# A change to a kernel

A Trainium2 kernel in raw Bass. Each change is traced through the code before it is run; then its result is given, and at the end why.

## The inputs

From the reference program:

~~~python
D_MODEL = 2048
BATCH = 1
SEQ = 256
DEPTH = 2
CHUNK = 64
MIX_WIDTH = D_MODEL
EPS = 1e-6
HEAD_DIM_A = 64
N_HEADS_A = (MIX_WIDTH // 2) // HEAD_DIM_A
N_KV_A = 4
GROUP_A = N_HEADS_A // N_KV_A
WINDOW = 128
WINDOW_CHUNKS = WINDOW // CHUNK
Q_BLOCK = 128
HIST = WINDOW_CHUNKS * CHUNK
KEY_SPAN = Q_BLOCK + HIST
NUM_BUCKETS = 32
MAX_DISTANCE = 128
LRU_WIDTH = MIX_WIDTH // 2
LRU_BLOCKS = 16
LRU_BLOCK_DIM = LRU_WIDTH // LRU_BLOCKS
CONV_WIDTH = 4
LRU_C = 8.0
HEAD_DIM_C = 128
N_HEADS_C = MIX_WIDTH // HEAD_DIM_C
SB_BLOCK = 128
D_FF = 4 * D_MODEL
Q_COLS = N_HEADS_A * HEAD_DIM_A
KV_COLS = N_KV_A * HEAD_DIM_A
OFF_K = Q_COLS
OFF_V = OFF_K + KV_COLS
OFF_X = OFF_V + KV_COLS
OFF_G = OFF_X + LRU_WIDTH
EVEN_IN = OFF_G + LRU_WIDTH
ODD_IN = 3 * MIX_WIDTH
N_EVEN = (DEPTH + 1) // 2
N_ODD = DEPTH // 2
kernel_name = "chunk_causal_hybrid_swa_rglru_stickbreak"
~~~

The reference program's inputs, by name, type and shape:

~~~text
x: float32 [1, 256, 2048]
rel_bias: float32 [32, 16]
norm_mix: float32 [2, 2048]
even_w_in: float32 [1, 2048, 3584]
even_conv_w: float32 [1, 4, 1024]
even_conv_b: float32 [1, 1024]
even_gate_a_w: float32 [1, 16, 64, 64]
even_gate_a_b: float32 [1, 1024]
even_gate_x_w: float32 [1, 16, 64, 64]
even_gate_x_b: float32 [1, 1024]
even_lru_lambda: float32 [1, 1024]
even_sinks: float32 [1, 16]
even_w_out: float32 [1, 2048, 2048]
odd_w_in: float32 [1, 2048, 6144]
odd_w_out: float32 [1, 2048, 2048]
norm_mlp: float32 [2, 2048]
w_up: float32 [2, 2048, 8192]
w_down: float32 [2, 8192, 2048]
final_norm: float32 [2048]
~~~

## The kernel

This version passes the check below. Parts that the changes do not touch are left out, as marked.

~~~python
import math
from contextlib import ExitStack
import numpy as np
import concourse.bass as bass
from concourse import mybir
F32 = mybir.dt.float32
F32R = mybir.dt.float32r
BF16 = mybir.dt.bfloat16
ALU = mybir.AluOpType
ACT = mybir.ActivationFunctionType
AX_X = mybir.AxisListType.X
P = 128
EPS = 1e-6
NEG = -1e30
LRU_C = 8.0
KT = 16
GC = 256
SUB_KT = 4
MIX = 14 * 1024 + 520
# ... lines 20 to 26 stand in the diff
LRU_SIGMOID = (33, 38, 44, 51)
LRU_TANH = (34, 39, 46, 52)
LRU_SQRT = (35, 39, 46, 53)
LRU_SCAN = (36, 39, 47, 53)
LRU_OUT = (45, 51, 54, 56)
LRU_OUT_LO = 2
LRU_LAMBDA = 12
def bucket_ranges(rels, num_buckets=32, max_distance=128):
# ... lines 35 to 37 left out
    for at, rel in enumerate(rels):
# ... lines 39 to 53 left out
def build(nc, x, rel_bias, norm_mix, even_w_in, even_conv_w, even_conv_b, even_gate_a_w, even_gate_a_b,
          even_gate_x_w, even_gate_x_b, even_lru_lambda, even_sinks, even_w_out, odd_w_in, odd_w_out,
          norm_mlp, w_up, w_down, final_norm, out):
    _, S, D = x.shape
    TB = S // P
    NF = D // P
    DFF = w_up.shape[2]
    CHUNKS = DFF // D
    NB, HA = rel_bias.shape
# ... lines 63 to 66 left out
    w_even_in, w_even_out = even_w_in[0], even_w_out[0]
    w_odd_in, w_odd_out = odd_w_in[0], odd_w_out[0]
    EVEN_IN_COLS = [2 * 512, 0, 512, 3 * 512, 4 * 512, 5 * 512, 6 * 512]
# ... lines 70 to 76 left out
    Q_END = Q_MLP1 + 8 * CHUNKS
    ctx = ExitStack()
    with ctx:
        def sb(name, shape, dt=F32):
            return ctx.enter_context(nc.sbuf_tensor(name, shape, dt))
        def sem(name):
            return ctx.enter_context(nc.semaphore(name))
        raw = sb("raw", [P, RAW_SLOTS, SUB_KT, GC])
        w_split = sb("w_split", [P, SPLIT_SLOTS, 2, SUB_KT, GC], F32R)
        w_hi, w_lo = w_split[:, :, 0], w_split[:, :, 1]
# ... lines 87 to 95 left out
        lg = relu_sq[:, 0:6].rearrange("p (b a) s -> p b (a s)", a=2)
        ssq = sb("ssq", [P, S])
        sq_part = sb("sq_part", [P, TB, 4])
        sq_tok = sb("sq_tok", [P, TB])
        std = sb("std", [P, S + TB])
        rstd_all = sb("rstd", [P, S + TB])
        rstd = rstd_all[:, 0:S]
        rstd_tok = rstd_all[:, S:S + TB]
        ident = sb("ident", [P, P])
# ... lines 105 to 110 left out
        psum = ctx.enter_context(nc.psum_tensor("psum", [P, 8, 512], F32))
# ... lines 112 to 126 left out
        relT, start_at = carve(at, [32])
        rel_vec, start_at = carve(start_at, [REL])
        prow, start_at = carve(start_at, [2, P])
        rel_rows, start_at = carve(start_at, [P])
# ... lines 131 to 139 left out
        smx = sb("smx", [P, 8, 8])
# ... lines 141 to 143 left out
        sp, at = carve(at, [2, 384])
# ... lines 145 to 150 left out
        y_tok, at = carve(0, [TB, D])
        g_fin, at = carve(at, [D])
        assert at <= MIX
        rel_dram = nc.dram_tensor("rel_dram", [HA, REL], F32, kind="Internal").ap()
        G_MIX, G_MLP, G_FIN = (0, 16), (32, 48), 64
        C_W, C_B, C_BA, C_BX, C_LAM = 0, 4 * NL, 5 * NL, 6 * NL, 7 * NL
        LAST_NORM = 4
# ... lines 158 to 160 left out
        lo_done = sem("lo_done")
        pe_count = sem("pe_count")
        cross_done = sem("cross_done")
        bank_free = sem("bank_free")
        relu_done = sem("relu_done")
        sq_done = sem("sq_done")
        ff_ready = sem("ff_ready")
# ... lines 168 to 181 stand in the diff
        rel_in = sem("rel_in")
        rel_zero, rel_t = sem("rel_zero"), sem("rel_t")
        rel_out = sem("rel_out")
        bias_in = [sem("bias_in0"), sem("bias_in1")]
        bias_ready = sem("bias_ready")
        out_done = sem("out_done")
        stick_const = sem("stick_const")
        const_done = sem("const_done")
        par_pe = sem("par_pe")
        par_done = sem("par_done")
        lam_act = sem("lam_act")
        dve_seq = sem("dve_seq")
        act_seq = sem("act_seq")
        pool_seq = sem("pool_seq")
        kpad_zero, kpad_done = sem("kpad_zero"), sem("kpad_done")
        v_pe = sem("v_pe")
        v_done = sem("v_done")
# ... lines 199 to 212 stand in the diff
        def order(Q):
            return LATE_ORDERS[Q] if late(Q) else range(8)
        def after_sub(Q, s, wide):
            if isinstance(s, int) and s < 0:
                return 10 * Q
# ... lines 218 to 222 left out
        def after_half(Q, tb):
            return 10 * Q + 8 + 2 * tb
# ... lines 225 to 243 left out
        def rows_512(v):
            return v.rearrange("p (t a) n -> p t (a n)", a=2)
        def load_quad(eng, Q, w, row, col, wide, places=range(8)):
            for s in places:
                slot = s % RAW_SLOTS
                if not (isinstance(Q, int) and 8 * Q + s < RAW_SLOTS):
                    eng.wait_ge(lo_done, 8 * Q + s - RAW_SLOTS + 1)
                if wide:
                    src = w[bass.ds(row + s * 2 * P, 2 * P), bass.ds(col, 2 * GC)]
                    eng.dma_start(rows_512(raw[:, slot]), src.rearrange("(t p) n -> p t n", p=P)).then_inc(raw_in[slot], 16)
                    continue
                g, kq = divmod(order(Q)[s], 4)
                src = w[bass.ds(row + kq * SUB_KT * P, SUB_KT * P), bass.ds(col + g * GC, GC)]
                eng.dma_start(raw[:, slot], src.rearrange("(t p) n -> p t n", p=P)).then_inc(raw_in[slot], 16)
        def split_hi(act, Q, s, wide=False):
            v = s + AHEAD
            slot, rs = v % SPLIT_SLOTS, v % RAW_SLOTS
            act.wait_ge(raw_in[rs], 16 * (2 * Q + v // RAW_SLOTS + 1))
            if not (isinstance(Q, int) and 8 * Q + v < SPLIT_SLOTS):
                act.wait_ge(pe_count, after_sub(Q, v - SPLIT_SLOTS, wide))
            act.activation(w_hi[:, slot], raw[:, rs], ACT.Copy).then_inc(hi_done, 1)
        def split_lo(dve, Q, s):
            v = s + AHEAD
            slot, rs = v % SPLIT_SLOTS, v % RAW_SLOTS
            dve.wait_ge(hi_done, 8 * Q + v + 1)
            dve.tensor_tensor(w_lo[:, slot], raw[:, rs], w_hi[:, slot].bitcast(F32), ALU.subtract).then_inc(lo_done, 1)
        def pe_sub(pe, Q, s, pos, op, ready, base, first, after_wide):
            g, kq = s // 4, s % 4
            slot = pos % SPLIT_SLOTS
            pe.wait_ge(lo_done, 8 * Q + pos + 1)
            if first:
                n = SUB_KT * (kq + 1)
                pe.wait_ge(ready, base + n)
            for j in range(2):
                i = 2 * g + j
                if kq == 0 and not (isinstance(Q, int) and Q == 0):
                    pe.wait_ge(bank_free, 4 * Q - 4 + (2 * j + 2 if g else 0) if after_wide else 4 * Q - 4 + i + 1)
                for kt in range(SUB_KT):
                    k = SUB_KT * kq + kt
                    hi = (psum[:, i, 0:2 * S], w_hi[:, slot, kt, j * P:(j + 1) * P], op[:, k, :])
                    lo = (psum[:, i, 0:S], w_lo[:, slot, kt, j * P:(j + 1) * P], op[:, k, 0:S])
                    for n, (o, l, r) in enumerate((hi, lo) if k % 2 == 0 else (lo, hi)):
                        ins = nc.tensor.matmul(o, l, r, start=(k == 0 and n == 0), stop=(k == KT - 1 and n == 1),
# ... lines 287 to 291 left out
        def pe_sub_wide(pe, Q, s, op, ready, base, first, after_wide):
            slot, pair = s % SPLIT_SLOTS, first % 2
            pe.wait_ge(lo_done, 8 * Q + s + 1)
            if first == 0:
                n = 2 * (s + 1)
                pe.wait_ge(ready, even_out_tiles(n) if isinstance(Q, int) and Q == Q_EVEN_OUT else base + n)
            hi, lo = rows_512(w_hi[:, slot]), rows_512(w_lo[:, slot])
            for tb in range(TB):
                acc = psum[:, 2 * pair + tb]
                if s == 0:
                    pe.wait_ge(bank_free, 4 * Q - 4 + (0 if after_wide else tb + 1))
                for kt in range(2):
                    k = 2 * s + kt
                    xh, xl = op[:, k, tb * P:(tb + 1) * P], op[:, k, S + tb * P:S + (tb + 1) * P]
                    nc.tensor.matmul(acc, xh, hi[:, kt], start=(k == 0), stop=False)
                    nc.tensor.matmul(acc, xh, lo[:, kt], start=False, stop=False)
                    ins = nc.tensor.matmul(acc, xl, hi[:, kt], start=False, stop=(k == KT - 1))
                if s == 7:
                    ins.then_inc(pe_count, 1 + tb)
            if s < 7:
                ins.then_inc(pe_count, 1)
# ... lines 313 to 328 left out
        def turn_pair(pe, bank, k):
            for j in range(2):
                for tb in range(TB):
                    ins = nc.tensor.transpose(psum[:, bank, j * S + tb * P:j * S + (tb + 1) * P],
                                              h[:, tb, (k + j) * P:(k + j + 1) * P], ident[:])
            ins.then_inc(tr_pe, 1)
        def turn_act(act, nrm, bank, k):
            act.wait_ge(tr_pe, 8 * nrm + k // 2 + 1)
            for j in range(2):
                g = norm_cols[nrm] + k + j
                act.activation(hg_op[:, k + j, 0:S], psum[:, bank, j * S:(j + 1) * S], ACT.Copy,
                               scale=pcol[:, 0, g:g + 1]).then_inc(tr_hi, 1)
        def turn_dve(dve, nrm, bank, k):
            dve.wait_ge(tr_hi, KT * nrm + k + 2)
            for j in range(2):
                g = norm_cols[nrm] + k + j
                dve.scalar_tensor_tensor(hg_op[:, k + j, S:2 * S], psum[:, bank, j * S:(j + 1) * S], pcol[:, 0, g:g + 1],
                                         hg_op[:, k + j, 0:S].bitcast(F32), ALU.mult, ALU.subtract).then_inc(hg_ready, 1)
        def turn_hook(nrm, n, Q):
            first = 0 if n == 3 else 1
            def hook(which, eng, s):
# ... lines 350 to 356 left out
        def square_act(act, nrm, n, tb):
            if nrm + n + tb:
                act.wait_ge(sq_done_tok, 8 * nrm + 2 * n + tb)
            act.activation(sq_out, h[:, tb, 4 * P * n:4 * P * (n + 1)], ACT.Square,
                           accum_out=sq_part[:, tb, n:n + 1]).then_inc(sq_done_tok, 1)
        def residual(which, eng, Q, n, nrm):
            cols = bass.ds(4 * P * n, 4 * P)
            for tb in range(TB):
                if which == "dve":
                    eng.wait_ge(pe_count, after_half(Q, tb))
                    eng.tensor_tensor(h[:, tb, cols], h[:, tb, cols], psum[:, 2 * (n % 2) + tb], ALU.add).then_inc(bank_free, 2)
                elif nrm is not None:
                    eng.wait_ge(bank_free, 4 * Q + 2 * tb + 2)
                    if n == 0 and tb == 0:
                        eng.wait_ge(ssq_done, nrm)
                        eng.wait_ge(bank_free, 4 * Q)
                    square_act(eng, nrm, n, tb)
        def hidden(which, eng, Q, W, g, U, n0):
# ... lines 375 to 383 left out
            for i in (2 * g, 2 * g + 1):
                eng.wait_ge(bank_free, 4 * Q + i + 1)
                eng.scalar_tensor_tensor(relu[:, i], total[:, i], 0.0, rstd, ALU.max, ALU.mult).then_inc(relu_done, 1)
# ... lines 387 to 391 left out
        def projected(which, eng, Q, W, g, dst, scale):
# ... lines 393 to 396 left out
            for i in (2 * g, 2 * g + 1):
                eng.wait_ge(bank_free, 4 * Q + i + 1)
                eng.scalar_tensor_tensor(dst(i), total[:, i], scale, rstd, ALU.mult, ALU.mult).then_inc(proj_done, 1)
        def projected_wide(which, eng, Q, o):
            tb = 0 if which == "act" else 1
            v, acc, r = v_tok[:, tb, 4 * P * o:4 * P * (o + 1)], psum[:, 2 * (o % 2) + tb], rstd_tok[:, tb:tb + 1]
            eng.wait_ge(pe_count, after_half(Q, tb))
            eng.wait_ge(rstd_done, 2 + 1)
            if which == "act":
                eng.activation(v, acc, ACT.Copy, scale=r).then_inc(v_done, 1)
            else:
                eng.wait_ge(v_done, o + 1)
                eng.tensor_scalar(v, acc, r, None, ALU.mult).then_inc(bank_free, 4)
        def quad_pe(pe, Q, op, ready, base, after_wide, hook=None):
            for place, s in enumerate(order(Q)):
                pe_sub(pe, Q, s, place, op, ready, base, s < 4, after_wide)
                if hook:
                    hook("pe", pe, place)
        def quad_pe_wide(pe, Q, op, ready, base, nth, after_wide, hook=None):
            for s in range(8):
# ... lines 417 to 422 stand in the diff
                (split_hi if which == "act" else split_lo)(eng, Q, s)
                for g in range(2):
                    if s == places[g]:
                        leave(which, eng, g)
                if hook:
                    hook(which, eng, s)
        def quad_split_wide(which, eng, Q, leave, hook=None, until=8):
            for s in range(8):
                if s < until:
                    if which == "act":
                        split_hi(eng, Q, s, True)
                    else:
                        split_lo(eng, Q, s)
# ... lines 436 to 439 left out
        def norm_sum(dve, n):
            dve.wait_ge(sq_done_tok, 8 * (n + 1))
# ... lines 442 to 444 left out
            for tb in range(TB):
                ins = dve.tensor_scalar(ssq[:, tb * P:(tb + 1) * P], ident[:], sq_tok[:, tb:tb + 1], None, ALU.mult)
            ins.then_inc(ssq_done, 1)
        def norm(which, eng, n):
            if which == "pe":
                eng.wait_ge(ssq_done, n + 1)
                eng.wait_ge(hg_ready, KT * n + 12)
                nc.tensor.matmul(psum[:, 4, 0:S], ones[:], ssq[:], start=True, stop=True)
                for tb in range(TB):
                    ins = nc.tensor.matmul(psum[:, 4, S + tb:S + tb + 1], ssq[:, tb * P:(tb + 1) * P], ones[:, 0:1],
                                           start=True, stop=True)
                ins.then_inc(norm_pe, 1)
            elif which == "dve":
                eng.wait_ge(norm_pe, n + 1)
                eng.tensor_scalar(std[:], psum[:, 4, 0:S + TB], 1.0 / D, EPS, ALU.mult, ALU.add).then_inc(var_done, 1)
                eng.wait_ge(std_done, n + 1)
                eng.reciprocal(rstd_all[:], std[:]).then_inc(rstd_done, 1)
                eng.wait_ge(rstd_done, n + 1)
            elif which == "act":
                eng.wait_ge(var_done, n + 1)
                eng.activation(std[:], std[:], ACT.Sqrt).then_inc(std_done, 1)
        def norm_hook(n):
            place = 5 if n == 0 else 3
            def hook(which, eng, s):
# ... lines 469 to 472 left out
            return hook
        seq = {"act": 0, "dve": 0, "pool": 0}
        seq_sem = {"act": act_seq, "dve": dve_seq, "pool": pool_seq}
        def link(which, eng, *instructions):
            for ins in instructions:
# ... lines 478 to 489 stand in the diff
            sp.dma_start(sinks[:], even_sinks[0].partition_broadcast(P)).then_inc(sink_in, 16)
        def start_act_loads(act):
            act.dma_start(prow[32:64, 0], norm_mlp.rearrange("l (t p) -> (l t) p", p=P)).then_inc(norm_in, 16)
            act.dma_start(prow[64:80, 0], final_norm.rearrange("(t p) -> t p", p=P)).then_inc(norm_in, 16)
            act.wait_ge(rel_zero, 1)
            act.dma_start(rel_rows[0:NB, 0:HA], rel_bias).then_inc(rel_in, 16)
        def start_pool(pool):
            pool.memset(ident[:], 0.0).then_inc(pool_seq, 1)
# ... lines 498 to 500 left out
            pool.affine_select(out=ident[:], in_=ident[:], compare_op=ALU.not_equal, fill=1.0, base=0,
                               pattern=[[-1, P]], channel_multiplier=1).then_inc(const_done, 1)
            pool.affine_select(out=zmask[:], in_=zmask[:], compare_op=ALU.is_ge, fill=0.0, base=0,
                               pattern=[[-1, P]], channel_multiplier=1).then_inc(const_done, 1)
            pool.wait_ge(const_done, CONSTS - 1)
            pool.tensor_copy(ident_b[:], ident[:]).then_inc(const_done, 1)
            pool.wait_ge(rel_t, 1)
            for b, r0, r1 in RANGES:
                pool.tensor_copy(rel_vec[0:HA, r0:r1], relT[0:HA, b:b + 1].to_broadcast([HA, r1 - r0])).then_inc(pool_seq, 1)
            pool.wait_ge(pool_seq, 2 + len(RANGES))
            pool.dma_start(rel_dram, rel_vec[0:HA]).then_inc(rel_out, 16)
# ... lines 512 to 522 left out
        def stick_const_pool(pool):
            pool.wait_ge(ff_ready, KT)
# ... lines 525 to 527 left out
            pool.affine_select(out=ntri, in_=ntri, compare_op=ALU.is_ge, fill=0.0, base=0,
                               pattern=[[-1, P]], channel_multiplier=1).then_inc(stick_const, 1)
        def bias_pool(pool, g):
            if g >= 2:
                pool.wait_ge(swa_lg, 3 * (g - 1))
            pool.wait_ge(rel_out, 16)
            src = bass.AP(rel_dram.tensor, rel_dram.offset + 4 * g * REL, [[1, P], [REL, 4], [1, 2 * P]])
# ... lines 535 to 546 stand in the diff
        def start_pe(pe):
# ... lines 548 to 564 stand in the diff
            x_act_square(act, m)
        def x_dve_lo(dve, m):
            turn_dve(dve, 0, 4 + m % 4, 2 * m)
# ... lines 568 to 575 stand in the diff
            x_act_pair(act, 2)
            x_act_pair(act, 3)
            split_hi(act, 0, 2 - AHEAD)
        def start_dve(dve):
# ... lines 580 to 591 stand in the diff
            split_lo(dve, 0, 2 - AHEAD)
        def lru_par_pe(pe):
            pe.wait_ge(lru_in, 16 * 5)
            pe.wait_ge(hg_ready, KT)
            nc.tensor.transpose(psum[:, 5, 0:8 * NL], prow[0:8 * NL, 1], ident[0:8 * NL, 0:8 * NL]).then_inc(par_pe, 1)
        def lru_par_dve(dve):
            dve.wait_ge(par_pe, 3)
            dve.tensor_copy(pcol[:, 1, 0:8 * NL], psum[:, 5, 0:8 * NL]).then_inc(par_done, 1)
        def lambda_act(act):
            act.wait_ge(par_done, 2)
            act.preload_act_table_set("natural_log_exp_and_others")
            link("act", act, act.activation(lam[:, 0], pcol[:, 1, C_LAM:C_LAM + NL], ACT.Abs))
            link("act", act, act.activation(lam[:, 1], lam[:, 0], ACT.Exp, scale=-1.0))
            act.activation(lam[:, 2], lam[:, 1], ACT.Ln, bias=1.0).then_inc(lam_act, 1)
        def lambda_dve(dve):
# ... lines 607 to 609 left out
            dve.tensor_scalar(half_c, lam[:, 3], LRU_C / 2, None, ALU.mult).then_inc(lam_act, 1)
            dve.tensor_scalar(minus_c, lam[:, 3], -LRU_C, None, ALU.mult).then_inc(lam_act, 1)
        half_c, minus_c = lam[:, 0], lam[:, 1]
        stages = {w: {} for w in ("pe", "act", "dve")}
        def at_key(which, key, fn, *a):
            stages[which].setdefault(key, []).append((fn, a))
        def stage_hook(first_quad, base, Q):
            def hook(which, eng, s):
# ... lines 618 to 620 left out
        def kpad_act(act):
            act.wait_ge(proj_done, 2)
            act.wait_ge(kpad_zero, 2)
            for e in range(2):
                for half in range(2):
                    act.activation(k_pad[64 * half:64 * half + 64, e::2, half, :], kv_t[64 * e:64 * e + 64, 0:2, :],
                                   ACT.Copy).then_inc(kpad_done, 1)
        def v_pe_stage(pe):
            pe.wait_ge(proj_done, 4)
            for m in range(2):
                for tb in range(TB):
                    ins = nc.tensor.transpose(psum[:, 4, tb * 256 + m * P:tb * 256 + (m + 1) * P],
                                              kv_t[:, 2 + m, tb * P:(tb + 1) * P], ident[:])
            ins.then_inc(v_pe, 1)
        def vdup_act(act):
            act.wait_ge(v_pe, 1)
            for c in (0, 64):
                act.activation(vdup.rearrange("p t g c -> p (t g) c")[:, :, c:c + 64],
                               psum[:, 4].rearrange("p (x d) -> p x d", d=64), ACT.Copy).then_inc(vdup_done, 1)
        def before(keys, key):
            return sum(k < key for k in keys)
        def swa_qk_pe(pe, g):
# ... lines 643 to 654 left out
            for c in range(4):
                ins = nc.tensor.matmul(psum[:, 5 + c // 2, (c % 2) * S:(c % 2 + 1) * S], q_t[:, g % 2, c // 2, P:2 * P],
                                       k_pad[:, g, c % 2, :], start=True, stop=True)
            ins.then_inc(swa_qk, 1)
        SHAPES = ((4, P), (2, S), (2, S))
        def part(v, n):
            return v.rearrange("p (c s) -> p c s", c=SHAPES[n][0])
        def swa_bias_dve(dve, g):
# ... lines 663 to 667 left out
            for n, src in enumerate((b[:, :, 0:P], b[:, 0:2, :], b[:, 2:4, :])):
                dve.tensor_tensor(part(lg[:, n], n), part(psum[:, 4 + n], n), src, ALU.add).then_inc(swa_lg, 1)
        def swa_max_dve(dve, g):
            for n, (c0, c1) in enumerate(((0, 4), (4, 6), (6, 8))):
                dve.wait_ge(swa_lg, 3 * g + n + 1)
                ins = dve.tensor_reduce(smx[:, 0, c0:c1], part(lg[:, n], n), AX_X, ALU.max)
                if n < 2:
                    ins.then_inc(dve_seq, 1)
# ... lines 676 to 682 left out
            link("dve", dve, dve.tensor_tensor(rows(1), rows(0), sink, ALU.max))
            link("dve", dve, dve.tensor_scalar(smx[:, 2], smx[:, 1], -1.0, None, ALU.mult))
            dve.tensor_tensor(rows(3), rows(2), sink, ALU.add).then_inc(swa_soft, 1)
        def swa_exp_act(act, g, n):
            act.wait_ge(swa_soft, g + 1)
            for c in range(SHAPES[n][0]):
                p = part(lg[:, n], n)[:, c]
                at = (0, 4, 6)[n] + c
                act.activation(p, p, ACT.Exp, bias=smx[:, 2, at:at + 1],
                               accum_out=smx[:, 4, at:at + 1]).then_inc(swa_exp, 1)
            if n == 2:
                act.activation(smx[:, 5], smx[:, 3], ACT.Exp).then_inc(swa_exp, 1)
        def swa_norm_dve(dve, g):
# ... lines 696 to 711 stand in the diff
                pe.wait_ge(lru_act, 4 * before(LRU_GATES, key))
            for c in range(4):
                nc.tensor.transpose(psum[:, 7, c * P:(c + 1) * P], lg[:, 0, c * P:(c + 1) * P], ident[:])
            for blk in range(2):
                for c in range(4):
                    a = (c % 2) * S + blk * P
                    ins = nc.tensor.transpose(psum[:, 4 + blk, c * P:(c + 1) * P], lg[:, 1 + c // 2, a:a + P], ident[:])
            ins.then_inc(swa_tr, 1)
        def swa_trcopy_act(act, g):
            act.wait_ge(swa_tr, g + 1)
            for n, bank in enumerate((7, 4, 5)):
                act.activation(prob_t[:, n], psum[:, bank], ACT.Copy).then_inc(swa_pt, 1)
# ... lines 724 to 728 left out
        def swa_views(g, half):
            ph = slice(64 * half, 64 * half + 64)
            src = psum[ph, 6:8].rearrange("p b (m e q) -> p e m b q", m=2, e=2)[:, half]
            hi = ff_op[ph, 2 * g:2 * g + 2, 0:S].rearrange("p m (b q) -> p m b q", b=2)
            lo = ff_op[ph, 2 * g:2 * g + 2, S:2 * S].rearrange("p m (b q) -> p m b q", b=2)
            return src, hi, lo
        def swa_out_act(act, g):
            act.wait_ge(swa_av, g + 1)
            for half in range(2):
                src, hi, _ = swa_views(g, half)
                act.activation(hi, src, ACT.Copy).then_inc(swa_hi, 1)
        def swa_out_dve(dve, g):
            dve.wait_ge(swa_hi, 2 * (g + 1))
            for half in range(2):
                src, hi, lo = swa_views(g, half)
                dve.tensor_tensor(lo, src, hi.bitcast(F32), ALU.subtract).then_inc(ff_ready, 1)
        def lru_conv_dve(dve, m, taps):
# ... lines 746 to 751 left out
            for w in taps:
                if w < 3:
                    dve.wait_ge(lru_tap, 6 * m + 2 * (3 - w))
                for t in range(2):
                    ct = 2 * m + t
                    cw = pcol[:, 1, C_W + NL * w + ct:C_W + NL * w + ct + 1]
                    src, acc = xpad[:, t, w:w + S], xc[:, m % 2, t]
                    if w == 3:
                        ins = dve.tensor_scalar(acc, src, cw, pcol[:, 1, C_B + ct:C_B + ct + 1], ALU.mult, ALU.add)
                    else:
                        ins = dve.scalar_tensor_tensor(acc, src, cw, acc, ALU.mult, ALU.add)
                    ins.then_inc(lru_tap if w else lru_xc, 1)
        def lru_gates_pe(pe, m):
# ... lines 765 to 767 left out
            pe.wait_ge(swa_lg, 3 * before([k + SWA_BIAS for k in SWA_FIRST], key))
            pe.wait_ge(swa_pt, 3 * before([k + SWA_TRCOPY for k in SWA_FIRST], key))
            if m:
                pe.wait_ge(lru_act, 4 * m)
            for t in range(2):
                for n in range(2):
                    ins = nc.tensor.matmul(psum[:, 4 + t, n * S:(n + 1) * S], gate_w[:, n, 2 * m + t], xc[:, m % 2, t],
                                           start=True, stop=True)
                ins.then_inc(lru_gate, 1)
# ... lines 777 to 788 left out
        def lru_tanh_act(act, m):
            for t in range(2):
                ct = 2 * m + t
                act.wait_ge(lru_act, 4 * m + 2 * t + 2)
                act.activation(g_s[:, t], gr[:, t], ACT.Tanh, scale=half_c[:, ct:ct + 1]).then_inc(lru_tanh, 1)
                act.activation(g_a[:, t], gr[:, t], ACT.Exp, scale=minus_c[:, ct:ct + 1]).then_inc(lru_a, 1)
        def lru_sqrt_act(act, m):
            act.wait_ge(lru_tanh, 2 * (m + 1))
            act.activation(g_s, g_s, ACT.Sqrt).then_inc(lru_sqrt, 1)
        def lru_in_pool(pool, m):
            pool.wait_ge(bias_ready, 8)
            pool.wait_ge(lru_act, 4 * (m + 1))
            pool.tensor_tensor(gi, gi, xc[:, m % 2], ALU.mult).then_inc(lru_gx, 1)
        def lru_scan_dve(dve, m):
# ... lines 803 to 807 left out
            for t in range(2):
                dve.tensor_tensor_scan(hs[:, 2 * m + t], g_a[:, t], g_s[:, t], 0.0, ALU.mult, ALU.add).then_inc(lru_hs, 1)
# ... lines 810 to 814 left out
        def lru_hi_act(act, m):
            act.wait_ge(lru_y, m + 1)
            n = NL + 2 * m
            act.activation(ff_op[:, n:n + 2, 0:S], gl, ACT.Copy).then_inc(lru_yhi, 1)
        def lru_out_dve(dve, m):
            dve.wait_ge(lru_gelu, m + 1)
            dve.wait_ge(lru_hs, 2 * (m + 1))
            dve.tensor_tensor(gl, gl, hs[:, 2 * m:2 * m + 2], ALU.mult).then_inc(lru_y, 1)
# ... lines 823 to 825 left out
                n = NL + 2 * m + t
                dve.tensor_tensor(ff_op[:, n, S:2 * S], gl[:, t], ff_op[:, n, 0:S].bitcast(F32),
                                  ALU.subtract).then_inc(ff_ready, 1)
        for m, k in ((4, 0), (5, 0), (6, 1), (7, 1)):
            at_key("pe", k, x_pe_pair, m)
# ... lines 831 to 838 stand in the diff
        at_key("pe", 10, v_pe_stage)
        at_key("act", 11, vdup_act)
        for g, k in enumerate(SWA_FIRST):
            at_key("pe", k, swa_qk_pe, g)
            at_key("dve", k + SWA_BIAS, swa_bias_dve, g)
            at_key("dve", k + SWA_MAX, swa_max_dve, g)
            for n in range(3):
                at_key("act", k + SWA_EXP[n], swa_exp_act, g, n)
            at_key("dve", k + SWA_NORM, swa_norm_dve, g)
            at_key("pe", k + SWA_TR, swa_tr_pe, g)
            at_key("act", k + SWA_TRCOPY, swa_trcopy_act, g)
            at_key("pe", k + SWA_AV, swa_av_pe, g)
            at_key("act", k + SWA_OUT, swa_out_act, g)
# ... lines 852 to 865 left out
        def even_in_leave(Q):
            q = Q - Q_EVEN_IN
            def leave(which, eng, g):
                scale = 1.0
# ... lines 870 to 872 left out
                elif q <= 2:
                    scale = 64 ** -0.5
# ... lines 875 to 913 left out
        def softplus_dve(dve, n):
            dve.wait_ge(sb_ln, n + 1)
            s = sp[:, n % 2]
            dve.scalar_tensor_tensor(s, psum[:, 4 + n % 2, 0:384], 0.0, s, ALU.max, ALU.add).then_inc(sb_sp, 1)
# ... lines 918 to 940 left out
        def out_act(act, n):
            act.wait_ge(sb_av, n + 1)
            act.activation(ff_op[:, n, 0:S], psum[:, 6 + n % 2, 0:S], ACT.Copy).then_inc(sb_hi, 1)
# ... lines 944 to 953 left out
        def odd_in_leave(Q):
            o = Q - Q_ODD_IN
            def leave(which, eng, g=None):
                scale = 1.0
# ... lines 958 to 963 left out
                else:
                    scale = P ** -0.5
# ... lines 966 to 971 left out
        def both(*hooks):
            def hook(which, eng, s):
                for f in hooks:
                    f(which, eng, s)
            return hook
        def run_quad(which, eng, Q, w, row, col, op, ready, base, leave, hook=None, after_wide=False):
            if which == "sp":
                load_quad(eng, Q, w, row, col, False, range(RAW_SLOTS, 8) if isinstance(Q, int) and Q == 0 else range(8))
            elif which == "pe":
                quad_pe(eng, Q, op, ready, base, after_wide, hook)
            else:
                quad_split(which, eng, Q, leave, hook)
        def run_quad_wide(which, eng, Q, w, row, col, op, ready, base, leave, nth, hook=None, after_wide=True, until=8):
# ... lines 985 to 991 stand in the diff
            for n, col in enumerate(cols):
                hook = stage_hook(Q0, key0, Q0 + n)
                if n == 0:
                    hook = both(norm_hook(nrm), hook)
                if n == 0 and nrm:
                    hook = both(turn_hook(nrm, 3, Q0 - 1), hook)
                if n < wide:
                    run_quad_wide(which, eng, Q0 + n, w, 0, col, hg_op, hg_ready, KT * nrm, leave_of(Q0 + n), n, hook)
                else:
                    run_quad(which, eng, Q0 + n, w, 0, col, hg_op, hg_ready, KT * nrm, leave_of(Q0 + n), hook,
                             wide > 0 and n == wide)
        def mixer_out(which, eng, w, Q0, base, nrm, first_quad, key0):
            for n in range(4):
                hook = stage_hook(first_quad, key0, Q0 + n)
                if n:
                    hook = both(hook, turn_hook(nrm, n - 1, Q0 + n - 1))
                def leave(which, eng, n=n):
                    residual(which, eng, Q0 + n, n, nrm)
                run_quad_wide(which, eng, Q0 + n, w, 0, 512 * n, ff_op, ff_ready, base, leave, n, hook, n > 0)
        def mlp(which, eng, layer, Q0, W0, A0, nrm):
            wu, wd = w_up[layer], w_down[layer]
            U0 = 4 * CHUNKS * layer
            last_layer = nrm + 1 == LAST_NORM
            def up(c, g, hook=None, after_wide=False):
                Q = Q0 + 8 * c + g
                run_quad(which, eng, Q, wu, 0, D * c + 512 * g, hg_op, hg_ready, KT * nrm,
                         lambda which, eng, grp: hidden(which, eng, Q, W0 + 4 * c + g, grp, U0 + 4 * c + g, 4 * g),
                         hook, after_wide)
# ... lines 1020 to 1026 stand in the diff
            for n in range(4):
                down(0, n)
            with eng.Fori(1, CHUNKS - 1) as c:
                up(c, 0, None, True)
                with eng.Fori(1, 4) as g:
                    up(c, g)
# ... lines 1033 to 1038 left out
            for n in range(4):
                if last_layer:
                    down(c, n, nrm + 1, end_hook, 8 - AHEAD if n == 3 else 8)
                else:
                    down(c, n, nrm + 1, turn_hook(nrm + 1, n - 1, Q0 + 8 * c + 4 + n - 1) if n else None)
        def program(which, eng):
            mixer_in(which, eng, w_even_in, Q_EVEN_IN, EVEN_IN_COLS, even_in_leave, 0, 0, 0)
            mixer_out(which, eng, w_even_out, Q_EVEN_OUT, A_EVEN, 1, Q_EVEN_IN, 0)
            mlp(which, eng, 0, Q_MLP0, W_MLP0, A_MLP0, 1)
            mixer_in(which, eng, w_odd_in, Q_ODD_IN, ODD_IN_COLS, odd_in_leave, 2, ODD, 4)
            mixer_out(which, eng, w_odd_out, Q_ODD_OUT, A_ODD, 3, Q_ODD_IN, ODD)
# ... lines 1050 to 1056 stand in the diff
        def gain_pool(pool):
            pool.wait_ge(ff_ready, A_MLP1)
            pool.dma_start(g_fin, final_norm.partition_broadcast(P)).then_inc(g_in, 16)
# ... lines 1060 to 1105 stand in the diff
            start_sync(sp)
            program("sp", sp)
            end_sync(sp)
        @block.gpsimd
        def _(pool):
# ... lines 1111 to 1156 left out
~~~

## The check

Each version is built for the chip and then run in the instruction-level simulator with its race detector on. The run must end, and the outputs must be finite and agree with the reference within bounds. A version can fail by a data race, a semaphore race, a deadlock, NaN or inf, wrong values, a read of memory that it has not written, or a refusal by the build. The simulator fills memory that was never written with NaN and refuses most reads of bytes that still belong to an earlier tile.

## Change 1, to the kernel above

~~~diff
--- before.py
+++ after.py
@@ -20,7 +20,7 @@
 AHEAD = 3
 RAW_SLOTS = 4
 SPLIT_SLOTS = 4
-SWA_FIRST = (12, 22, 33, 45)
+SWA_FIRST = (13, 23, 33, 45)
 SWA_BIAS, SWA_MAX, SWA_EXP, SWA_NORM, SWA_TR, SWA_TRCOPY, SWA_AV, SWA_OUT = 1, 1, (3, 4, 6), 6, 8, 8, 9, 9
 LRU_CONV = ((29, 29), (33, 33), (37, 38), (42, 42))
 LRU_GATES = (32, 36, 44, 50)
@@ -168,14 +168,14 @@
         ssq_done = sem("ssq_done")
         sq_done_tok = sem("sq_done_tok")
         tr_pe, tr_hi = sem("tr_pe"), sem("tr_hi")
-        g_in, fin_mul, fin_last = sem("g_in"), sem("fin_mul"), sem("fin_last")
+        g_in, fin_mul = sem("g_in"), sem("fin_mul")
         hg_ready = sem("hg_ready")
         norm_pe = sem("norm_pe")
         var_done = sem("var_done")
         std_done = sem("std_done")
         rstd_done = sem("rstd_done")
         proj_done = sem("proj_done")
-        x_in = [sem(f"x_in{i}") for i in range(4)]
+        x_in = [sem(f"x_in{i}") for i in range(5)]
         norm_in, lru_in = sem("norm_in"), sem("lru_in")
         gate_in = sem("gate_in")
         sink_in = sem("sink_in")
@@ -199,14 +199,14 @@
         vdup_done = sem("vdup_done")
         swa_qk, swa_soft, swa_exp, swa_r, swa_p = sem("swa_qk"), sem("swa_soft"), sem("swa_exp"), sem("swa_r"), sem("swa_p")
         swa_tr, swa_pt, swa_av, swa_hi = sem("swa_tr"), sem("swa_pt"), sem("swa_av"), sem("swa_hi")
-        swa_lg = sem("swa_lg")
+        swa_lg, swa_p_last = sem("swa_lg"), sem("swa_p_last")
         lru_xc, lru_gate, lru_act, lru_tanh, lru_a, lru_sqrt, lru_gx = (
             sem("lru_xc"), sem("lru_gate"), sem("lru_act"), sem("lru_tanh"), sem("lru_a"), sem("lru_sqrt"), sem("lru_gx"))
         lru_tap = sem("lru_tap")
         lru_hs, lru_gelu, lru_y, lru_yhi = sem("lru_hs"), sem("lru_gelu"), sem("lru_y"), sem("lru_yhi")
         sb_z, sb_ln, sb_sp, sb_cum, sb_w = sem("sb_z"), sem("sb_ln"), sem("sb_sp"), sem("sb_cum"), sem("sb_w")
         sb_av, sb_hi = sem("sb_av"), sem("sb_hi")
-        y_done = [sem("y_done0"), sem("y_done1")]
+        y_done, y_act = [sem("y_done0"), sem("y_done1")], sem("y_act")
         LATE_ORDERS = {Q_EVEN_IN: (0, 4, 1, 5, 2, 6, 3, 7)}
         def late(Q):
             return isinstance(Q, int) and Q in LATE_ORDERS
@@ -417,6 +417,22 @@
                 pe_sub_wide(pe, Q, s, op, ready, base, nth, after_wide)
                 if hook:
                     hook("pe", pe, s)
+        def quad_pe_last(pe, Q, op, ready, base):
+            for s in range(4):
+                pe_sub_wide(pe, Q, s, op, ready, base, 3, True)
+            for tb in range(TB):
+                acc = psum[:, 2 + tb]
+                for s in range(4, 8):
+                    slot = s % SPLIT_SLOTS
+                    pe.wait_ge(lo_done, 8 * Q + s + 1)
+                    hi, lo = rows_512(w_hi[:, slot]), rows_512(w_lo[:, slot])
+                    for kt in range(2):
+                        k = 2 * s + kt
+                        xh, xl = op[:, k, tb * P:(tb + 1) * P], op[:, k, S + tb * P:S + (tb + 1) * P]
+                        nc.tensor.matmul(acc, xh, hi[:, kt], start=False, stop=False)
+                        nc.tensor.matmul(acc, xh, lo[:, kt], start=False, stop=False)
+                        ins = nc.tensor.matmul(acc, xl, hi[:, kt], start=False, stop=(k == KT - 1))
+                ins.then_inc(pe_count, 4 - 2 * tb)
         def quad_split(which, eng, Q, leave, hook=None):
             places = (6, 7) if late(Q) else (4, 7)
             for s in range(8):
@@ -478,12 +494,13 @@
                 ins.then_inc(seq_sem[which], 1)
                 seq[which] += 1
             eng.wait_ge(seq_sem[which], seq[which])
+        X_COLS = ((0, 256), (256, 512), (512, 1024), (1024, 1536), (1536, D))
         def start_sync(sp):
             sp.dma_start(prow[0:32, 0], norm_mix.rearrange("l (t p) -> (l t) p", p=P)).then_inc(norm_in, 16)
-            for c in range(4):
-                cols = slice(4 * c * P, 4 * (c + 1) * P)
-                sp.dma_start(h[:, :, cols], x[0, :, cols].rearrange("(b p) d -> p b d", p=P)).then_inc(x_in[c], 16)
-                load_quad(sp, 0, w_even_in, 0, EVEN_IN_COLS[0], False, (c,))
+            for c, (a, b) in enumerate(X_COLS):
+                sp.dma_start(h[:, :, a:b], x[0, :, a:b].rearrange("(b p) d -> p b d", p=P)).then_inc(x_in[c], 16)
+                if c:
+                    load_quad(sp, 0, w_even_in, 0, EVEN_IN_COLS[0], False, (c - 1,))
             sp.dma_start(prow[C_W:C_W + 4 * NL, 1], even_conv_w[0].rearrange("w (t p) -> (w t) p", p=P)).then_inc(lru_in, 16)
             for at_row, v in ((C_B, even_conv_b), (C_BA, even_gate_a_b), (C_BX, even_gate_x_b), (C_LAM, even_lru_lambda)):
                 sp.dma_start(prow[at_row:at_row + NL, 1], v[0].rearrange("(t p) -> t p", p=P)).then_inc(lru_in, 16)
@@ -535,12 +552,12 @@
             pool.dma_start(bias[:, g % 2], src).then_inc(bias_in[g % 2], 16)
             pool.wait_ge(bias_in[g % 2], 16 * (g // 2 + 1))
             if g >= 2:
-                pool.wait_ge(swa_p, 3 * (g - 1))
+                pool.wait_ge(swa_p, 2 * (g - 1))
             pool.memset(bias[0:64, g % 2, :, 0:64], NEG).then_inc(bias_ready, 1)
             pool.memset(bias[64:128, g % 2, :, 192:256], NEG).then_inc(bias_ready, 1)
         def x_pe_pair(pe, m):
-            if m % 2 == 0:
-                pe.wait_ge(x_in[m // 2], 16)
+            if m < 2 or m % 2 == 0:
+                pe.wait_ge(x_in[m if m < 2 else 1 + m // 2], 16)
             if m >= 4:
                 pe.wait_ge(hg_ready, 2 * (m - 4) + 2)
             turn_pair(pe, 4 + m % 4, 2 * m)
@@ -548,17 +565,21 @@
             pe.wait_ge(const_done, CONSTS)
             pe.wait_ge(norm_in, 16 * 3)
             nc.tensor.transpose(psum[:, 0, 0:80], prow[0:80, 0], ident[0:80, 0:80]).then_inc(par_pe, 1)
+            x_pe_pair(pe, 0)
+            x_pe_pair(pe, 1)
             pe.wait_ge(rel_in, 16)
             nc.tensor.transpose(psum[:, 1, 0:NB], rel_rows[0:NB], ident[0:NB, 0:NB]).then_inc(par_pe, 1)
-            for m in range(4):
-                x_pe_pair(pe, m)
+            x_pe_pair(pe, 2)
+            x_pe_pair(pe, 3)
             pe.wait_ge(par_done, 1)
         def x_act_hi(act, m):
             if m == 0:
                 act.wait_ge(par_done, 1)
             turn_act(act, 0, 4 + m % 4, 2 * m)
         def x_act_square(act, m):
-            act.wait_ge(x_in[m // 2], 16)
+            act.wait_ge(x_in[1 + m // 2], 16)
+            if m < 2:
+                act.wait_ge(x_in[0], 16)
             square_act(act, 0, m // 2, m % 2)
         def x_act_pair(act, m):
             x_act_hi(act, m)
@@ -568,8 +589,8 @@
         def start_act(act):
             act.preload_act_table(ACT.Square)
             x_act_hi(act, 0)
+            x_act_hi(act, 1)
             split_hi(act, 0, 0 - AHEAD)
-            x_act_hi(act, 1)
             split_hi(act, 0, 1 - AHEAD)
             x_act_square(act, 0)
             x_act_square(act, 1)
@@ -580,12 +601,12 @@
             dve.memset(rel_rows[0:NB], 0.0).then_inc(rel_zero, 1)
             dve.wait_ge(par_pe, 1)
             dve.tensor_copy(pcol[:, 0, 0:80], psum[:, 0, 0:80]).then_inc(par_done, 1)
+            dve.wait_ge(par_done, 1)
+            x_dve_lo(dve, 0)
+            x_dve_lo(dve, 1)
+            split_lo(dve, 0, 0 - AHEAD)
             dve.wait_ge(par_pe, 2)
             dve.tensor_copy(relT[0:HA], psum[0:HA, 1, 0:NB]).then_inc(rel_t, 1)
-            dve.wait_ge(par_done, 1)
-            x_dve_lo(dve, 0)
-            split_lo(dve, 0, 0 - AHEAD)
-            x_dve_lo(dve, 1)
             split_lo(dve, 0, 1 - AHEAD)
             x_dve_lo(dve, 2)
             x_dve_lo(dve, 3)
@@ -696,16 +717,22 @@
             dve.wait_ge(swa_exp, 9 * (g + 1))
             link("dve", dve, dve.tensor_tensor(smx[:, 6], smx[:, 4], smx[:, 5], ALU.add))
             dve.reciprocal(smx[:, 7], smx[:, 6]).then_inc(swa_r, 1)
+            dve.wait_ge(swa_r, g + 1)
+            swa_scale(dve, 2, swa_p_last)
+        def swa_scale(eng, n, signal):
+            c0, c1 = ((0, 4), (4, 6), (6, 8))[n]
+            p = part(lg[:, n], n)
+            r = smx[:, 7, c0:c1].unsqueeze(2).to_broadcast([P, c1 - c0, SHAPES[n][1]])
+            eng.tensor_tensor(p, p, r, ALU.mult).then_inc(signal, 1)
         def swa_norm_pool(pool, g):
             pool.wait_ge(bias_ready, 2 * min(g + 2, 4))
             pool.wait_ge(swa_r, g + 1)
-            for n, (c0, c1) in enumerate(((0, 4), (4, 6), (6, 8))):
-                p = part(lg[:, n], n)
-                r = smx[:, 7, c0:c1].unsqueeze(2).to_broadcast([P, c1 - c0, SHAPES[n][1]])
-                pool.tensor_tensor(p, p, r, ALU.mult).then_inc(swa_p, 1)
+            swa_scale(pool, 0, swa_p)
+            swa_scale(pool, 1, swa_p)
         def swa_tr_pe(pe, g):
             key = SWA_FIRST[g] + SWA_TR
-            pe.wait_ge(swa_p, 3 * (g + 1))
+            pe.wait_ge(swa_p, 2 * (g + 1))
+            pe.wait_ge(swa_p_last, g + 1)
             if g:
                 pe.wait_ge(ff_ready, even_out_count(("swa", g - 1)))
             if before(LRU_GATES, key):
@@ -831,8 +858,8 @@
         for m in range(4, 8):
             at_key("act", m - 4, x_act_pair, m)
             at_key("dve", m - 4, x_dve_lo, m)
-        at_key("pe", 3, lru_par_pe)
-        at_key("dve", 4, lru_par_dve)
+        at_key("pe", 8, lru_par_pe)
+        at_key("dve", 9, lru_par_dve)
         at_key("act", 9, kpad_act)
         at_key("act", LRU_LAMBDA, lambda_act)
         at_key("dve", LRU_LAMBDA + 2, lambda_dve)
@@ -985,7 +1012,10 @@
             if which == "sp":
                 load_quad(eng, Q, w, row, col, True)
             elif which == "pe":
-                quad_pe_wide(eng, Q, op, ready, base, nth, after_wide, hook)
+                if isinstance(Q, int) and Q == Q_END - 1:
+                    quad_pe_last(eng, Q, op, ready, base)
+                else:
+                    quad_pe_wide(eng, Q, op, ready, base, nth, after_wide, hook)
             else:
                 quad_split_wide(which, eng, Q, leave, hook, until)
         def mixer_in(which, eng, w, Q0, cols, leave_of, nrm, key0, wide):
@@ -1020,7 +1050,7 @@
             def down(c, n, prep=None, hook=None, until=8):
                 Q = Q0 + 8 * c + 4 + n
                 run_quad_wide(which, eng, Q, wd, D * c, 512 * n, ff_op, ff_ready, A0 + KT * c,
-                              lambda which, eng: residual(which, eng, Q, n, prep), n, hook, n > 0, until)
+                              (lambda which, eng: residual(which, eng, Q, n, prep)) if until == 8 else end_leave, n, hook, n > 0, until)
             up(0, 0, both(norm_hook(nrm), turn_hook(nrm, 3, Q0 - 1)), True)
             with eng.Fori(1, 4) as g:
                 up(0, g)
@@ -1050,7 +1080,6 @@
             mlp(which, eng, 1, Q_MLP1, W_MLP1, A_MLP1, 3)
         Q_LAST = Q_END - 4
         LAST_COLS = slice(3 * 512, D)
-        PIECES = ((0, 512), (512, 1024), (1024, 3 * 512), (3 * 512, D))
         def end_hook(which, eng, s):
             if which == "act" and s == 0:
                 eng.preload_act_table(ACT.Sqrt)
@@ -1060,46 +1089,51 @@
             pool.wait_ge(g_in, 16)
             for n in range(3):
                 pool.wait_ge(bank_free, 4 * (Q_LAST + n) + 4)
-                for tb in range(TB):
-                    cols = slice(4 * P * n, 4 * P * (n + 1))
-                    pool.tensor_tensor(y_tok[:, tb, cols], h[:, tb, cols], g_fin[:, cols], ALU.mult).then_inc(fin_mul, 1)
-        def end_scale(which, eng, tb):
-            eng.wait_ge(rstd_done, LAST_NORM + tb + 1)
-            eng.wait_ge(fin_mul, 6)
-            r = rstd_tok[:, tb:tb + 1]
-            for a, b in PIECES:
-                y = y_tok[:, tb, a:b]
-                if b == D:
-                    eng.wait_ge(fin_last, tb + 1)
+                cols = slice(4 * P * n, 4 * P * (n + 1))
+                pool.tensor_tensor(y_tok[:, 1, cols], h[:, 1, cols], g_fin[:, cols], ALU.mult).then_inc(fin_mul, 1)
+        def end_leave(which, eng):
+            for tb in range(TB):
+                v, r = std[:, S + tb:S + tb + 1], rstd_tok[:, tb:tb + 1]
                 if which == "act":
-                    ins = eng.activation(y, y, ACT.Copy, scale=r)
-                else:
-                    ins = eng.tensor_scalar(y, y, r, None, ALU.mult)
-                ins.then_inc(y_done[tb], 1)
+                    eng.wait_ge(bank_free, 4 * Q_END - 4 + 2 * tb + 2)
+                    square_act(eng, LAST_NORM, 3, tb)
+                    eng.wait_ge(var_done, LAST_NORM + tb + 1)
+                    eng.activation(v, v, ACT.Sqrt).then_inc(std_done, 1)
+                    continue
+                eng.wait_ge(pe_count, after_half(Q_END - 1, tb))
+                eng.tensor_tensor(h[:, tb, LAST_COLS], h[:, tb, LAST_COLS], psum[:, 2 + tb], ALU.add).then_inc(bank_free, 2)
+                eng.wait_ge(sq_done_tok, 8 * LAST_NORM + 7 + tb)
+                link("dve", eng, eng.tensor_reduce(sq_tok[:, tb:tb + 1], sq_part[:, tb:tb + 1], AX_X, ALU.add))
+                eng.tensor_scalar(v, sq_tok[:, tb:tb + 1], 1.0 / D, EPS, ALU.mult, ALU.add).then_inc(var_done, 1)
+                eng.wait_ge(std_done, LAST_NORM + tb + 1)
+                eng.reciprocal(r, v).then_inc(rstd_done, 1)
+                eng.wait_ge(rstd_done, LAST_NORM + tb + 1)
+                if tb == 0:
+                    eng.wait_ge(g_in, 16)
+                    eng.wait_ge(bank_free, 4 * Q_END - 2)
+                    for a, b in ((0, 1024), (1024, D)):
+                        eng.scalar_tensor_tensor(y_tok[:, 0, a:b], h[:, 0, a:b], r, g_fin[:, a:b],
+                                                 ALU.mult, ALU.mult).then_inc(y_done[0], 1)
         def end_dve(dve):
-            dve.wait_ge(g_in, 16)
-            for tb in range(TB):
-                dve.wait_ge(bank_free, 4 * Q_END - 4 + 2 * tb + 2)
-                dve.tensor_tensor(y_tok[:, tb, LAST_COLS], h[:, tb, LAST_COLS], g_fin[:, LAST_COLS], ALU.mult).then_inc(fin_last, 1)
-                dve.wait_ge(sq_done_tok, 8 * LAST_NORM + 7 + tb)
-                link("dve", dve, dve.tensor_reduce(sq_tok[:, tb:tb + 1], sq_part[:, tb:tb + 1], AX_X, ALU.add))
-                dve.tensor_scalar(std[:, S + tb:S + tb + 1], sq_tok[:, tb:tb + 1], 1.0 / D, EPS,
-                                  ALU.mult, ALU.add).then_inc(var_done, 1)
-                dve.wait_ge(std_done, LAST_NORM + tb + 1)
-                dve.reciprocal(rstd_tok[:, tb:tb + 1], std[:, S + tb:S + tb + 1]).then_inc(rstd_done, 1)
-            end_scale("dve", dve, 0)
+            r = rstd_tok[:, 1:2]
+            dve.wait_ge(fin_mul, 3)
+            dve.tensor_scalar(y_tok[:, 1, 1024:1536], y_tok[:, 1, 1024:1536], r, None, ALU.mult).then_inc(y_done[1], 1)
+            dve.wait_ge(bank_free, 4 * Q_END)
+            dve.scalar_tensor_tensor(y_tok[:, 1, LAST_COLS], h[:, 1, LAST_COLS], r, g_fin[:, LAST_COLS],
+                                     ALU.mult, ALU.mult).then_inc(y_done[1], 1)
         def end_act(act):
-            for tb in range(TB):
-                act.wait_ge(var_done, LAST_NORM + tb + 1)
-                v = std[:, S + tb:S + tb + 1]
-                act.activation(v, v, ACT.Sqrt).then_inc(std_done, 1)
-            end_scale("act", act, 1)
+            act.wait_ge(rstd_done, LAST_NORM + 2)
+            act.wait_ge(fin_mul, 3)
+            act.activation(y_tok[:, 1, 0:1024], y_tok[:, 1, 0:1024], ACT.Copy, scale=rstd_tok[:, 1:2]).then_inc(y_act, 1)
         def end_sync(sp):
-            for n, (a, b) in enumerate(PIECES):
-                for tb in range(TB):
-                    sp.wait_ge(y_done[tb], n + 1)
-                    sp.dma_start(out[0, tb * P:(tb + 1) * P, a:b], y_tok[:, tb, a:b]).then_inc(out_done, 16)
-            sp.wait_ge(out_done, 16 * TB * len(PIECES))
+            for n, (a, b) in enumerate(((0, 1024), (1024, D))):
+                sp.wait_ge(y_done[0], n + 1)
+                sp.dma_start(out[0, 0:P, a:b], y_tok[:, 0, a:b]).then_inc(out_done, 16)
+            sp.wait_ge(y_act, 1)
+            sp.dma_start(out[0, P:S, 0:1024], y_tok[:, 1, 0:1024]).then_inc(out_done, 16)
+            sp.wait_ge(y_done[1], 2)
+            sp.dma_start(out[0, P:S, 1024:D], y_tok[:, 1, 1024:D]).then_inc(out_done, 16)
+            sp.wait_ge(out_done, 16 * 4)
         block = ctx.enter_context(nc.Block())
         @block.sync
         def _(sp):
~~~

### Trace

1. The hunks, in order.
- `SWA_FIRST` moves two stage keys, 12 to 13 and 22 to 23.
- Semaphores: `fin_last` goes; `x_in` has five; `swa_p_last` and `y_act` are new.
- `quad_pe_last` is new: banks 2 and 3, `pe_count`, split slots 0-3.
- `X_COLS`: x arrives in five pieces of `h`, with weight places 0-3 after pieces 1-4.
- The pool wait becomes `swa_p` 2(g-1); `x_pe_pair` waits on the new pieces.
- `start_pe`: pairs 0 and 1 (banks 4, 5) precede the `rel_rows` transpose (bank 1). `x_act_square` waits change.
- `start_act`: `x_act_hi(1)` precedes the first split.
- `start_dve`: the `relT` copy (bank 1) moves after `split_lo(dve, 0, 0 - AHEAD)`.
- SWA scaling: part 2 of `lg` goes to the vector engine, parts 0 and 1 stay on pool.
- `lru_par_pe` and `lru_par_dve` (bank 5) move to keys 8 and 9.
- The last quad's dispatch and `end_leave`, and the tail: `y_tok`, `std`, `rstd_tok`, the output DMAs.

2. `SWA_FIRST`. Transposes fall on keys 21, 31, 41, 53, and `LRU_GATES` are 32, 36, 44, 50. At key 31 `before(LRU_GATES, key)` is 0, as at 30. At the first gate key 32, bias keys 14 and 24 give 2 and copy keys 21 and 31 give 2, so PE waits `swa_lg` 6 and `swa_pt` 6 before banks 4 and 5 are rewritten. The SWA outputs at 32 and 42 keep their places before and among the LRU outputs at 47, 53, 56, 58. The printed counts close.

3. x pieces. Pair m covers columns 256m to 256m+256. m=0 waits `x_in[0]`, m=1 `x_in[1]`, m=2 `x_in[2]` (512-1024, also m=3 by PE's order), m=4 `x_in[3]`, m=6 `x_in[4]`. Squares use `1 + m // 2`: n=0 takes piece 1, and `if m < 2` adds piece 0; n=3 takes piece 4. Every byte read has its DMA waited for.

4. Start-up cycle? PE transposes `prow` into bank 0 (`par_pe` 1), then pairs 0 and 1, then waits `rel_in`. That DMA needs only `rel_zero`, the vector engine's leading memset. The vector engine copies `pcol` (`par_done` 1), ScalarE turns pairs 0 and 1, and the vector engine does lo(0), lo(1), `split_lo` 0, then `dve.wait_ge(par_pe, 2)`. None of these needs `rel_t`. No deadlock.

5. Who protects bank 1? It is written by `nc.tensor.transpose(psum[:, 1, 0:NB], ...)` and read by `dve.tensor_copy(relT[0:HA], psum[0:HA, 1, 0:NB]).then_inc(rel_t, 1)`. The next write is in quad 0. `order(0)` starts with s=0, so g=0 and i runs over 0 and 1: j=1 writes `psum[:, 1, 0:2 * S]` at the first place.
PE's waits before that write:
- `pe.wait_ge(par_done, 1)`: raised by the `pcol` copy, before the `relT` copy.
- `lo_done` >= 8*0+0+1 = 1: raised by `split_lo(dve, 0, 0 - AHEAD)`, for which v=0.
- `hg_ready` >= 0+4: lo(0) and lo(1) raise two each, both before that split.
- `bank_free`: skipped, because `not (isinstance(Q, int) and Q == 0)` is false.
Pairs 2 and 3 have m < 4, so they wait only on `x_in[2]`, a DMA.

6. Was the old order covered? The old vector order was: `pcol` copy, `relT` copy, `par_done` wait, lo(0), `split_lo` 0. `lo_done` 1 then came from an instruction behind the bank 1 read, so the first matmul came after it. Now the copy stands behind both that split and lo(1). `lo_done` 1 and `hg_ready` 4 are both reached while the copy may not have been issued. Only `split_lo(dve, 0, 1 - AHEAD)`, giving `lo_done` 2, comes after it, and PE asks for 2 only at place 1, for banks 2 and 3. `rel_t` is waited for by pool only in the printed lines. The read and the matmul write of bank 1 are therefore unordered: the same bytes in columns 0-31, and the same bank and quadrant. The Trainium skill's PSUM page says two engines on one bank and quadrant at once are a collision and that the hardware does not arbitrate.

7. Does timing hide it? PE's wait for `x_in[2]` usually lets the copy finish first, but that DMA says nothing about the vector engine. A detector that follows semaphore order finds no edge. The lines of the block that calls `start_pe` are left out; the printed `start_pe` ends at `par_done`, and `run_quad` leads straight to `pe_sub`.

8. SWA scaling. `swa_r` g+1 precedes both users. Pool raises `swa_p` twice per group and the vector engine raises `swa_p_last` once; PE waits 2(g+1) and g+1 before transposing all three parts. The vector read of `lg[:, 2]` follows `swa_exp` 9(g+1). Pool's memset for g=2 waits `swa_p` 2, group 0's total. Reuse of `lg` and `smx` by the next group rests on left-out lines 663-667.

9. `lru_par_pe` at key 8. `hg_ready` 16 has freed banks 4-7, and `par_pe` 3 is still the third raise. `lambda_act` at 12 waits `par_done` 2, raised at key 9. The query matmul into bank 5 comes at key 13; its waits are left out. Whether `prow` is overlaid by then depends on left-out carving, so nothing is charged.

10. `quad_pe_last`. s=0..3 raise `pe_count` by 4, tb=0 adds 4 for 10Q+8, and tb=1 adds 2 for 10Q+10. Those match `after_half`. Splits v=4..7 need only subs 0..3 done, and `until` 5 gives v up to 7. Banks are 2+tb with pair 1. This closes.

11. Tail. `bank_free` goes 4*Q_END-2, then 4*Q_END. `var_done`, `std_done` and `rstd_done` run 5, 6 alternately between the two engines, with no cycle. `end_act` waits `rstd_done` 6 and `fin_mul` 3, and pool raises 3. `y_done[0]` reaches 2, `y_done[1]` 2 and `y_act` 1; four output DMAs give 64. Row block 0 of `y_tok` is written whole before it is sent.

12. Weighing: everything printed balances except bank 1. The first matmul group of quad 0 overwrites it without waiting for the moved `relT` copy. It is met near the start, ahead of the places in steps 8 and 9 that rest on left-out lines. The forecast is a data race on PSUM bank 1 between TensorE's write and VectorE's read; the remaining doubt is a hidden `rel_t` wait, or a detector that only sees actual overlap.

Verdict before the run: it fails with a data race (chance of passing: 14 in 100).

### Result

The version failed with a data race.

~~~text
PsumBankConflict: PSUM bank conflict (core 0): PE WRITE(psum) and the earlier DVE READ(psum) both use PSUM bank 1, partitions 0-31, and nothing orders them: the earlier instruction is DVE instruction #8 and engine PE is only synchronized with DVE instructions through #7.
Prior Instruction I-5534 : DVE TensorCopy wait:S[par_pe]>=2 out=[dt.float32@mix_set+9728:[[14856, 16], [1, 32]]] in=[dt.float32@psum_set+512:[[4096, 16], [1, 32]]]  update:S[rel_t]++1
Current Instruction I-8744 :  PE Matmult out=[dt.float32@psum_set+512:[[4096, 128], [1, 512]]] in=[dt.float32r@hg_op_set:[[8192, 128], [1, 512]], dt.float32r@w_split_set+128:[[8192, 128], [1, 128]]] start_tensor_calc=True stop_tensor_calc=False tile_size=(128, 128) tile_position=(0, 0) 
~~~

## Trying a fix

Steps 5 and 6 found this fault: DVE instruction #8 is the `relT` copy (`par_pe` 2, raising `rel_t`) on bank 1, and PE knows DVE only through #7, `split_lo` 0. PE must wait for `rel_t` 1 before quad 0; this keeps the moved copy in place.

~~~diff
--- before.py
+++ after.py
@@ -573,4 +573,5 @@
             x_pe_pair(pe, 3)
             pe.wait_ge(par_done, 1)
+            pe.wait_ge(rel_t, 1)
         def x_act_hi(act, m):
             if m == 0:
~~~

The copy raises `rel_t` on completion, so every matmul of quad 0 now comes after its read of bank 1. No cycle arises: the copy needs `par_pe` 2, pairs 0 and 1 and the first split, all fed by PE work ahead of the new wait. No count changes. The remaining risk is a second fault resting on left-out lines, such as the later `prow` transpose or the reuse of `smx`. Chance of passing: 85 in 100.

The patched version passed the check.

The pass confirms that PE's wait for `rel_t` supplies the missing order; the patched version was not run on a chip. It is a cure and keeps the moved copy. It also holds the first group's bank 0 matmuls, so their overlap with the copy is given up. "All fed by PE work ahead of the new wait" is too narrow: the first split also needs a weight DMA. That `start_pe` runs ahead of quad 0 on PE rests on left-out lines.

## Why change 1 failed

The rule is that accesses of two engines to one PSUM bank and quadrant need a semaphore order, here between a read and the next write; the Trainium skill's PSUM page gives it. Before the change the copy preceded the first split, so `lo_done` 1 covered the read. By that page an overlap on a chip raises an error and mostly gives the reader wrong data; an early matmul would also overwrite the `relT` source.

The trace in hindsight. Steps 5 and 6 decided it: the copy fell behind `lo_done` 1 and `hg_ready` 4, the newest VectorE signals that PE waits for before quad 0's first write of bank 1.

Step 2 is false in "SWA outputs at 32 and 42 keep their places before and among the LRU outputs": the moved keys are 13+9=22 and 23+9=32, both before 47; 42 did not change and is before 47 too, so neither 32 nor 42 lies among those outputs.

Step 6 is false in saying that only `split_lo(dve, 0, 1 - AHEAD)` comes after the copy: `x_dve_lo(dve, 2)`, `x_dve_lo(dve, 3)` and the third split follow it too, though PE waits for none of them before quad 0's first write of bank 1.

Step 11 is false in "Row block 0 of `y_tok` is written whole before it is sent": columns 0 to 1024 may leave at `y_done[0]` 1, before the rest need be written.

Step 7's "usually lets the copy finish first" is a guess that no run tested. Steps 8 and 9 leave points on omitted lines; the patched version passed with those lines as they stand. The first result settles step 12's doubts: no hidden wait orders the pair, and the detector reports missing order.

To carry over. When an access to a PSUM bank and quadrant is moved later on its engine, list the semaphore values that the next access from another engine waits for, and check that one of them is still raised by the moved access or by an instruction, on any engine, that is ordered after it.
